# A change to a kernel

A Trainium2 kernel in raw Bass. Each change is traced through the code before it is run; then its result is given, and at the end why.

## The inputs

From the reference program:

~~~python
D_MODEL = 1024
BATCH = 1
SEQ = 256
DEPTH = 1
HEAD_DIM = 64
SWA_HEADS = 8
SWA_KV_HEADS = 2
SWA_WINDOW = 128
SWA_BLOCK = 128
RNN_WIDTH = D_MODEL
RNN_BLOCKS = 16
RNN_BLOCK_WIDTH = RNN_WIDTH // RNN_BLOCKS
RNN_CONV = 4
RGLRU_C = 8.0
MOBA_HEADS = 8
MOBA_BLOCK = 256
MOBA_TOPK = 3
NUM_BUCKETS = 32
MAX_DISTANCE = 2048
D_FF = 2816
FFN_CONV = 3
RMS_EPS = 1e-6
NEG_INF = -1e30
N_BRANCH = 3
SWA_Q = SWA_HEADS * HEAD_DIM
SWA_KV = SWA_KV_HEADS * HEAD_DIM
MOBA_W = MOBA_HEADS * HEAD_DIM
IN_WIDTHS = (SWA_Q, SWA_KV, SWA_KV, RNN_WIDTH, RNN_WIDTH, MOBA_W, MOBA_W, MOBA_W, N_BRANCH * D_MODEL)
IN_OFFSETS = tuple(sum(IN_WIDTHS[:i + 1]) for i in range(len(IN_WIDTHS) - 1))
D_IN = sum(IN_WIDTHS)
D_MIX = SWA_Q + RNN_WIDTH + MOBA_W
DEPTH_2 = 2
MEM_LEN = 256
CONV_D = D_MODEL
CONV_K = 31
N_HEADS = 8
V_DIM = 2 * HEAD_DIM
QK_D = N_HEADS * 2 * HEAD_DIM
ATTN_D = N_HEADS * V_DIM
Q_BLOCK = 128
N_BUCKETS = 32
MAX_DISTANCE_2 = 128
POOL_WINDOWS = (2, 4, 8, 16)
X_HEADS = 4
def setup_inputs(seed=0):
    out = dict(first_inputs(seed))
    for name, value in second_inputs(seed + 1).items():
        if name != "x":
            out[name + "_2"] = value
    return out
def setup_inputs(seed=0):
    import zlib
    import numpy as np
    out = dict(_drawn_inputs(seed))
    spreads = {}
    factors = {'norm_mix': 5.022,
     'norm_ffn': 2.702,
     'qnorm_a': 8.0,
     'knorm_a': 8.0,
     'sinks': 8.0,
     'rnn_conv_b': 7.56,
     'rnn_gate_a_b': 8.0,
     'rnn_gate_x_b': 8.0,
     'qnorm_c': 8.0,
     'knorm_c': 8.0,
     'ffn_conv_b': 6.599,
     'conv_dw_b_2': 2.894,
     'conv_ln_b_2': 6.385,
     'attn_lam_2': 5.036}
    for name, (base, spread) in spreads.items():
        noise = np.random.default_rng([zlib.crc32(name.encode()), seed]).standard_normal(out[name].shape)
        drawn = base * np.exp(spread * noise) if base else spread * noise
        out[name] = __import__('jax').numpy.asarray(drawn.astype(out[name].dtype))
    for name, factor in factors.items():
        out[name] = (out[name] * factor).astype(out[name].dtype)
    return out
~~~

## The kernel

This version passes the check below. Parts that the changes do not touch are left out, as marked.

~~~python
import math
from contextlib import ExitStack
import concourse.bass as bass
from concourse import mybir
F32 = mybir.dt.float32
F32R = mybir.dt.float32r
ALU = mybir.AluOpType
ACT = mybir.ActivationFunctionType
AX_X = mybir.AxisListType.X
P = 128
T = 256
TT = T // P
D = 1024
NF = D // P
DFF = 2816
HD = 64
LINE = 384
ROWS = P * (LINE + 1)
# ... lines 19 to 21 left out
CONV_K = 31
RNN_K = 4
FFN_K = 3
LAYERS = 2
UNIT_KT = 4
COLS = 256
# ... lines 28 to 33 stand in the diff
W_IN_1 = dict(qa=(0, 512), ka=(512, 128), va=(640, 128), xr=(768, 1024), yr=(1792, 1024), qc=(2816, 512),
              kc=(3328, 512), vc=(3840, 512), g=(4352, 3072))
W_IN_2 = dict(a=0, gt=1024, q=2048, k=3072, v=4096, pool=5120, gates=6144)
COL = {}
ROW_TILES = []
def _layout():
    def tile(parts):
        base = sum(n for n, _ in ROW_TILES)
        at = 0
# ... lines 43 to 61 left out
def plan(stop=None):
    S = []
    units = []
    readers = {}
    stat = [0]
# ... lines 67 to 70 left out
    def add(kind, **k):
        S.append((kind, k))
    def gemm(w, col, kts, x, evac, ft0=0, form="F", cols=COLS, side=(), src=None, **k):
# ... lines 74 to 77 left out
        for j in range(n):
            nk = min(per, kts - j * per)
            u = dict(k, n=len(units), w=w, col=col, kt0=j * per, nkt=nk, x=x, ft0=ft0, form=form, cols=cols,
                     pair=p["id"], first=j == 0, last=j == n - 1, src=src)
# ... lines 82 to 91 left out
    def order():
        seen, last, splits, raw = {}, None, [], []
        for kind, k in S:
            if k.get("s") is not None and k["s"] not in seen:
                seen[k["s"]] = last
                last = k["s"]
# ... lines 98 to 110 left out
    def split(buf, gen, src, fts=NF, ft0=0, **k):
# ... lines 112 to 136 left out
    def x_stats(key):
        flush_residual()
        s = new_stat()
        for p in range(4):
            add("square", key=key, src="x", p=p, v=xv[0])
        add("stat", key=key, s=s)
        add("rstd", key=key, s=s, out="RX")
# ... lines 144 to 178 left out
    def done(tag):
        return stop == tag
    def residual(key, form, **k):
        xv[0] += 1
        pending.append(dict(key=key, form=form, v=xv[0], **k))
# ... lines 184 to 201 left out
    first_mods, behind = [], []
    for n in range(3, NF):
        first, second, sums = mod_vector(n, initial, 2 * n)
        first_mods += [first, on_pe.pop(0), second] + behind
        behind = [sums]
    first_mods += on_pe + behind + [("mod_sum", dict(first=0, count=2 * NF, s=initial))]
# ... lines 208 to 213 stand in the diff
        add("bias_rows", which=i)
# ... lines 215 to 221 stand in the diff
    waiting, normed = [], []
    def qk_units(name, n, dst, gain):
        for j in range(n):
            s = new_stat()
            normed.append(s)
            b = len(normed) % 2
            k = dict(dst=dst, ft=2 * j, b=b, before=normed[-3] if len(normed) > 2 else None)
# ... lines 229 to 234 left out
            waiting.append(dict(dst=dst, ft=2 * j, gain=gain, s=s, b=b))
# ... lines 236 to 283 left out
    def mod_slots(chunks):
        slots, behind = [], []
        for n in chunks:
            s = new_stat()
            first, second, sums = mod_vector(n, s, 0)
# ... lines 289 to 302 left out
    first = len(moba) * 3 // 7
# ... lines 304 to 338 left out
        key = f"l{l}f{i}"
# ... lines 340 to 356 left out
    def z2(l, name, j, evac, form="F", **k):
        gemm("w_in_2", W_IN_2[name] + j * COLS, NF, ("H", f"l{l}m"), evac, form=form, l=l, **k)
    def mixer(l):
        key = f"l{l}m"
# ... lines 361 to 366 left out
        def keys_values():
            add("rstd_cols", key=key, s=new_stat())
            for j in range(4):
                z2(l, "k", j, "evac_scaled", dst="k", ft=2 * j, by=1.0)
            add("hankel", which=2, l=l, after=("unit", readers["HID"]))
            for j in range(4):
                z2(l, "v", j, "evac_v2", form="T", dst="v", c0=j * COLS)
            z2(l, "q", 0, "evac_scaled", dst="q", ft=0, by=HD ** -0.5)
# ... lines 375 to 381 stand in the diff
                add("window", l=l, g=g, gen=key + "p", after=after, s=new_stat())
            inputs(2)
            query(1)
            window(3)
            inputs(0)
            window(2)
            query(2)
            window(1)
# ... lines 390 to 406 left out
        last = collect(merge_attention)
# ... lines 408 to 436 left out
        key, mem = f"l{l}c", f"l{l}cm"
# ... lines 438 to 478 left out
def build(nc, a, out, scratch, marks, final, stop=None):
    steps, splits, raws, stat_before = plan(stop)
    ctx = ExitStack()
    sb = lambda name, shape, dt=F32: ctx.enter_context(nc.sbuf_tensor(name, shape, dt))
    RAWB = sb("raw_weights", [P, RAW, UNIT_KT, COLS])
    WH, WL = sb("weights_hi", [P, SPLIT, UNIT_KT, COLS], F32R), sb("weights_lo", [P, SPLIT, UNIT_KT, COLS], F32R)
    X, Y = sb("x_res", [P, NF, T]), sb("y", [P, NF, T])
    SQ = sb("squares", [P, NF, T])
    RX, RY, RQ = sb("rstd_x", [P, T]), sb("rstd_y", [P, T]), sb("rstd_q", [P, 2, T])
    RT = sb("rstd_tok", [P, TT])
    ASQ = sb("small_squares", [P, 2, 2, T])
    CT = sb("param_cols", [P, NCOLS])
    HALFB = sb("half_gate_bias", [P, 2 * NF])
    MODC = sb("mod_cols", [P, 48])
    ACC = sb("mod_partial", [P, 2, COLS])
    CC, SP4, QG = sb("silu_c", [P, NF]), sb("softplus4", [P, NF]), sb("qk_gains", [P, 4])
    ONES, IDENT, HEADS = (sb(n, [P, P]) for n in ("ones", "ident", "headsum"))
    EPS = sb("eps", [P, 4])
    LAM, SINK = sb("neg_lam", [P, LAYERS]), sb("neg_sinks", [P, 8])
    NM, DEN, RD, ES = sb("neg_max", [P, 4]), sb("den", [P, 4]), sb("rden", [P, 4]), sb("sink_exp", [P, 4])
    HH, HL = sb("h_hi", [P, NF, T], F32R), sb("h_lo", [P, NF, T], F32R)
    def overlay(**shapes):
        with ExitStack() as c:
            return {n: c.enter_context(nc.sbuf_tensor(n, *(s if isinstance(s, tuple) else (s,)), F32)
                                       if not isinstance(s, tuple) else nc.sbuf_tensor(n, s[0], s[1]))
# ... lines 504 to 519 left out
                  win=[P, 4, T + P])
    o_c = overlay(mh=([P, NF, T], R), ml=([P, NF, T], R), xq=[P, NF, T], xk=[P, NF, T], xv=[P, TT, D],
                  e3=[P, 2, 2, T], pt3=[P, 2 * 512], memt=[P, TT, D], memf=[P, NF, T],
                  msq=[P, NF, T], rm=[P, T])
    o_o = overlay(otok=[P, TT, D])
    o_b1["bt1"] = o_b1["rg"][:, 0]
    RT8 = sb("adapt_gain", [P, NF])
# ... lines 527 to 534 stand in the diff
    STAT = PB[:, 3, :]
    TURN = PB[:, 2, :]
    PV = PB[:, 2, :]
    names = [f"raw_landed{i}" for i in range(RAW)] + [
        "consts_in", "ident_in", "x_in", "bias_in", "small_in", "windows_in", "hankel_in", "line_out", "bias_rows", "mem_in", "rows_in", "blocks_in", "y_out",
        "weights_rounded", "weights_rest", "gemm_done", "act_drain", "vec_drain", "act_norm", "vec_norm", "pe_norm",
        "act_attn", "vec_attn", "pe_attn", "act_rnn", "vec_rnn", "pe_rnn", "act_ffn", "vec_ffn", "act_split",
        "vec_split", "act_conv", "vec_conv", "hidden_rest", "vec_mod", "c_in", "rows_in2", "act_gelu", "vec_gelu", "pe_mod", "act_setup", "vec_setup",
        "pe_setup", "pool_setup"]
    sems = {n: ctx.enter_context(nc.semaphore(n)) for n in names}
    count = {}
    def up(name, reached=None, by=1):
        count[name] = count.get(name, 0) + by
        if reached is not None:
            marks[reached] = (name, count[name])
        return count[name]
    def mark(reached, name):
        marks[reached] = (name, count[name])
    def at(*reached):
        assert reached in marks or not final, reached
        return marks.get(reached, (None, 1))[1]
    def done(reached):
        assert reached in marks or not final, reached
        name, value = marks.get(reached, (names[0], 1))
        return sems[name], value
# ... lines 560 to 566 left out
    BUF = {"x": X, "y": Y, "qa": o_b1["qa"], "ka": o_b1["ka"], "qc": o_b1["qc"], "kc": o_b1["kc"], "va": o_b1["va"],
           "vc": o_b1["vc"], "XC": o_b1["xc"], "q": o_m["q"], "k": o_m["k"], "v": o_m["v"], "xq": o_c["xq"],
           "xk": o_c["xk"], "xv": o_c["xv"], "memf": o_c["memf"], "pt": o_m["pu"][:].rearrange("p f t -> p (f t)").rearrange("p (b d) -> p b d", b=TT), "TMP": o_m["tmp2"],
           }
    def col(name, i=0, n=1):
        return CT[:, COL[name][0] + i:COL[name][0] + i + n]
# ... lines 573 to 579 stand in the diff
        wide = buf[:, i].rearrange("p k n -> p (k n)").rearrange("p (k n) -> p k n", n=u["cols"])
        return wide[:, 0:u["nkt"], :]
    def att(cfg, i):
        if cfg in ("swa", "moba"):
            q, k, v = (o_b1["qa"], o_b1["ka"], o_b1["va"]) if cfg == "swa" else (o_b1["qc"], o_b1["kc"], o_b1["vc"])
            kt = i // 2 if cfg == "swa" else i
            vcol = (lambda m: (i // 2) * HD) if cfg == "swa" else (lambda m: (2 * i + m) * HD)
            return dict(maps=2, q=[q[64 * m:64 * m + 64, i, :] for m in (0, 1)],
# ... lines 588 to 599 left out
        return dict(maps=1, q=[[q[:, 2 * i + f, :] for f in (0, 1)]], k=[[k[:, 2 * i + f, :] for f in (0, 1)]],
                    v=[[v[:, b, (2 * i + f) * P:(2 * i + f + 1) * P] for b in (0, 1)] for f in (0, 1)],
                    hank=None, E=o_c["e3"], PT=o_c["pt3"], o=q[:, 2 * i:2 * i + 2, :], causal=False, pack="cross",
                    hname=None)
# ... lines 604 to 610 left out
        src, f, gen = k["src"], k["f"], k["gen"]
# ... lines 612 to 630 left out
    def _(sp):
# ... lines 632 to 634 left out
        src = {"norm_mix": a["norm_mix"], "norm_ffn": a["norm_ffn"], "b_mod": a["b_mod"],
               "rnn_conv_w": a["rnn_conv_w"], "rnn_conv_b": a["rnn_conv_b"], "gate_a_b": a["rnn_gate_a_b"],
               "gate_x_b": a["rnn_gate_x_b"], "lambda": a["rnn_lambda"], "ffn_conv_w": a["ffn_conv_w"],
               "ffn_conv_b": a["ffn_conv_b"]}
# ... lines 639 to 643 left out
        def load_rows(tiles, sem, mark):
            for i in tiles:
                for name, at_, n in ROW_TILES[i][1]:
# ... lines 647 to 653 left out
                    first = used.get(name, 0)
# ... lines 655 to 658 left out
        for u in raws:
# ... lines 660 to 678 left out
            dst = RAWB[:, r % RAW, 0:u["nkt"], :] if u["src"] == "dup" else unit_of(RAWB, r % RAW, u)
            sem = f"raw_landed{r % RAW}"
            if u["src"] == "dup":
                for g in range(4):
                    c = u["col"] + (g // 2) * HD
                    sp.dma_start(dst[:, :, g * HD:(g + 1) * HD], w[:, :, c:c + HD]).then_inc(sems[sem], 16)
                    up(sem, ("landed", r), by=16)
            else:
                sp.dma_start(dst, w[:, :, u["col"]:u["col"] + u["cols"]]).then_inc(sems[sem], 16)
                up(sem, ("landed", r), by=16)
        sp.wait_ge(sems["act_setup"], at("otok"))
# ... lines 690 to 692 left out
    def _(pe):
        state = dict(att=None, scores=None)
        def stat_free(s):
            if stat_before.get(s) is not None:
                pe.wait_ge(*done(("stat_read", stat_before[s])))
        def pe_unit(u):
            xh, xl = xbuf(*u["x"])
# ... lines 700 to 710 stand in the diff
                    f = u["ft0"] + u["kt0"] + kt
# ... lines 712 to 719 stand in the diff
                        else:
                            mm = pe.matmul(ps[:, c, 0:u["cols"]], x[:, f, c * P:(c + 1) * P],
                                           unit_of(w, m, u)[:, kt, :], start=start, stop=stop_)
            mm.then_inc(sems["gemm_done"], 1)
            up("gemm_done", ("unit", u["n"]))
        def pe_window(k):
            ps, u, g = STAT.rearrange("p (a t) -> p a t", a=2), BUF["pt"], k["g"]
            stat_free(k["s"])
            pe.wait_ge(*done(("tm", "pt", k["l"], g * COLS)))
# ... lines 729 to 733 left out
            mm.then_inc(sems["pe_norm"], 1)
            up("pe_norm", ("stat", k["s"]))
        def pe_params(k):
# ... lines 737 to 739 left out
            else:
                pe.wait_ge(sems["rows_in2"], at("rows2"))
                pe.wait_ge(sems["act_setup"], at("lines_read"))
# ... lines 743 to 747 left out
        def pe_turn_x(k):
# ... lines 749 to 755 left out
        def pe_mod(u):
            if u["by"] == "vector":
                return
            pe.wait_ge(*done(("landed", u["raw"])))
            pe.wait_ge(sems["vec_setup"], at("cc"))
# ... lines 761 to 764 left out
            mm.then_inc(sems["pe_mod"], 1)
            up("pe_mod", ("free", u["raw"]))
            mark(("mod_cols", u["s"]), "pe_mod")
        def pe_mod_col(k):
            stat_free(k["s"])
            pe.wait_ge(sems["vec_mod"], at("mod_partial", k["turn"]))
            for i in range(2):
                mm = pe.matmul(STAT[:, k["at"] + i:k["at"] + i + 1], ACC[:, k["turn"] % 2, i * P:(i + 1) * P],
                               ONES[:, 0:1], start=True, stop=True)
            mm.then_inc(sems["pe_mod"], 1)
            up("pe_mod", ("mod_added", k["turn"]))
            mark(("mod_cols", k["s"]), "pe_mod")
# ... lines 777 to 782 stand in the diff
                               start=True, stop=True)
            mm.then_inc(sems["pe_setup"], 1)
            up("pe_setup", ("lines_ps",))
        def pe_stat(k):
            squares = o_c["msq"] if k["key"].endswith("cm") else SQ
            stat_free(k["s"])
            pe.wait_ge(sems["vec_setup"], at("ones"))
            for f in range(NF):
                pe.wait_ge(sems["act_norm"], at("sq", k["key"], f // 2))
# ... lines 792 to 797 stand in the diff
            pe.wait_ge(sems["act_drain"], at("sqy", k["s"], k["c"]))
            for f in (2 * k["c"], 2 * k["c"] + 1):
                mm = pe.matmul(STAT[:, 0:T], ONES[:], SQ[:, f, :], start=f == 0, stop=f == NF - 1)
            mm.then_inc(sems["pe_norm"], 1)
            up("pe_norm", ("stat", k["s"]) if k["c"] == 3 else None)
        def pe_rstd_cols(k):
            stat_free(k["s"])
            src = o_c["rm"] if k["key"].endswith("cm") else RX
            pe.wait_ge(sems["act_norm"], at("rstd", k["key"]))
            for t in range(TT):
                mm = pe.transpose(STAT[:, t * P:(t + 1) * P], src[:, t * P:(t + 1) * P], IDENT[:])
            mm.then_inc(sems["pe_norm"], 1)
            up("pe_norm", ("rt_ps", k["s"]))
        def pe_qk_norm(k):
            stat_free(k["s"])
            pe.wait_ge(sems["act_drain"], at("asq", k["dst"], k["ft"]))
            pe.wait_ge(sems["consts_in"], at("consts"))
            mm = pe.matmul(STAT[:, :], HEADS[:], ASQ[:, k["b"]].rearrange("p a t -> p (a t)"), start=True, stop=True)
            mm.then_inc(sems["pe_norm"], 1)
            up("pe_norm", ("stat", k["s"]))
        def pe_scores(k):
# ... lines 819 to 825 left out
                pe.wait_ge(sems["act_setup"], at("lines_read"))
            state["scores"] = (k["cfg"], k["i"])
            if k["cfg"] in ("swa", "moba"):
                pe.wait_ge(sems["vec_norm"], at("qk", "qa" if k["cfg"] == "swa" else "qc", k["i"] // 2 * 2))
                pe.wait_ge(sems["vec_norm"], at("qk", "ka", 0))
            elif k["cfg"][:4] == "diff":
                pe.wait_ge(sems["vec_drain"], at("fm", "q", int(k["cfg"][-1]), k["i"] // 2 * 2))
            else:
                pe.wait_ge(sems["vec_drain"], at("fm", "xq", int(k["cfg"][-1]), 2 * k["i"]))
                pe.wait_ge(sems["vec_drain"], at("fm", "xk", int(k["cfg"][-1]), 6))
            for qt in range(2):
                nk = P * (qt + 1) if c["causal"] else T
                for m in range(c["maps"]):
                    ps = scores_at(c, qt, m, nk)
# ... lines 840 to 905 left out
            mm.then_inc(sems["pe_norm"], 1)
# ... lines 907 to 912 left out
            mm.then_inc(sems["pe_norm"], 1)
            up("pe_norm", ("stat", k["s"]))
        def pe_mem_turn(k):
# ... lines 916 to 920 left out
            for half in range(2):
                if half:
                    pe.wait_ge(sems["vec_norm"], at("memf", f"l{k['l']}", 0))
# ... lines 924 to 928 left out
                mm.then_inc(sems["pe_norm"], 1)
                up("pe_norm", ("mem_ps", k["l"], half))
        def pe_finish(k):
            pe.wait_ge(sems["vec_norm"], at("x", last_x, 3))
            for p in last_pairs:
                pe.wait_ge(sems["act_drain"], at("evac", p))
            for t in range(TT):
                for f in range(NF):
# ... lines 937 to 943 stand in the diff
        for kind, k in steps:
            if kind in parts:
                parts[kind](k)
    @block.scalar
    def _(act):
        state = dict(rq=None)
        def hi(m):
# ... lines 951 to 953 left out
            act.wait_ge(*done(("landed", u["raw"])))
            if m >= SPLIT:
                act.wait_ge(sems["gemm_done"], at("unit", splits[m - SPLIT]["n"]))
            act.copy(unit_of(WH, m % SPLIT, u), unit_of(RAWB, u["raw"] % RAW, u)).then_inc(sems["weights_rounded"], 1)
            up("weights_rounded", ("rounded", m))
        def rstd(dst, src, scale, eps, sem, name, s):
            act.activation(dst, src, ACT.Ln, bias=EPS[:, eps:eps + 1], scale=scale).then_inc(sems[sem], 1)
            act.wait_ge(sems[sem], up(sem, ("stat_read", s)))
            act.activation(dst, dst, ACT.Exp, scale=-0.5).then_inc(sems[sem], 1)
            up(sem, name)
        def act_setup(k):
            act.wait_ge(sems["c_in"], at("c_in"))
            act.activation(o_set["sgc"][:], o_set["c_cols"][:], ACT.Tanh, scale=0.5).then_inc(sems["act_setup"], 1)
            act.wait_ge(sems["act_setup"], up("act_setup", ("c_tanh",)))
        def act_params(k):
# ... lines 969 to 971 left out
                act.copy(CT[:, at_:at_ + n], PBF[:, i * P:i * P + n]).then_inc(sems["act_setup"], 1)
                act.wait_ge(sems["act_setup"], up("act_setup", ("cols", k["part"])))
            if k["part"] == 0:
                act.activation(o_set["spt"][:, 0, :], col("lambda", 0, 8), ACT.Abs).then_inc(sems["act_setup"], 1)
                act.wait_ge(sems["act_setup"], up("act_setup"))
                act.activation(o_set["spt"][:, 0, :], o_set["spt"][:, 0, :], ACT.Exp, scale=-1.0).then_inc(sems["act_setup"], 1)
                act.wait_ge(sems["act_setup"], up("act_setup", ("sp_exp",)))
                act.mul(HALFB[:, 0:8], col("gate_a_b", 0, 8), 0.5).then_inc(sems["act_setup"], 1)
                act.wait_ge(sems["act_setup"], up("act_setup"))
                act.mul(HALFB[:, 8:16], col("gate_x_b", 0, 8), 0.5).then_inc(sems["act_setup"], 1)
                act.wait_ge(sems["act_setup"], up("act_setup", ("half_bias",)))
                act.wait_ge(sems["vec_setup"], at("lam_sum"))
                act.activation(o_set["lams"][:], o_set["lams"][:], ACT.Exp).then_inc(sems["act_setup"], 1)
                act.wait_ge(sems["act_setup"], up("act_setup", ("lam_exp",)))
        def act_bias(k):
            act.wait_ge(sems["pe_setup"], at("lines_ps"))
            for i in range(3):
                act.copy(o_set["lines"][:, i, :], PB[0:8, i, 0:LINE]).then_inc(sems["act_setup"], 1)
                act.wait_ge(sems["act_setup"], up("act_setup", ("lines_read",)))
        def act_log_exp(k):
            act.preload_act_table_set("natural_log_exp_and_others")
        def act_square(k):
            p = k["p"]
            of_x = k["src"] == "x"
            squares = SQ if of_x else o_c["msq"]
            act.wait_ge(*done(("x", k["v"], p) if of_x else ("memf", k["key"][:2], p // 2)))
            act.activation(squares[:, 2 * p:2 * p + 2, :], BUF[k["src"]][:, 2 * p:2 * p + 2, :],
                           ACT.Square).then_inc(sems["act_norm"], 1)
            up("act_norm", ("sq", k["key"], p))
        def act_rstd(k):
# ... lines 1002 to 1007 stand in the diff
                if k["after"] is not None:
                    act.wait_ge(sems["gemm_done"], at("unit", k["after"]))
                act.activation(HH[:, f, :], Y[:, f, :], ACT.Identity, bias=MODC[:, 8 * k["shift"] + f:8 * k["shift"] + f + 1]).then_inc(sems["act_split"], 1)
                up("act_split", ("split_hi", "H", k["key"], f))
        def act_split(k):
            h = xbuf(k["buf"], k["gen"])[0]
            f = k["f"]
            act.wait_ge(*done(ready_of(k)))
            if k["after"] is not None:
                act.wait_ge(sems["gemm_done"], at("unit", k["after"]))
            src = source(k)
            c = k.get("col")
            scale = 0.5 if k.get("half") else 1.0
            act.activation(h[:, k["ft0"] + f, :], src, ACT.Copy, scale=col(c[0], c[1] + f) if c else scale).then_inc(sems["act_split"], 1)
            up("act_split", ("split_hi", k["buf"], k["gen"], k["ft0"] + f))
        def act_evac_y(k):
            act.wait_ge(sems["gemm_done"], at("unit", k["last_unit"]))
            ft = k["ft"]
            if k["sq"] is None:
                act.copy(Y[:, ft:ft + 2, :], slot(k["id"])).then_inc(sems["act_drain"], 1)
                up("act_drain", ("evac", k["id"]))
                mark(("y", k["yk"], ft // 2), "act_drain")
                return
            act.activation(SQ[:, ft:ft + 2, :], slot(k["id"]), ACT.Square).then_inc(sems["act_drain"], 1)
            up("act_drain", ("sqy", k["sq"], ft // 2))
            for i in range(2):
                act.activation(Y[:, ft + i, :], slot(k["id"])[:, i, :], ACT.Copy,
                               scale=col(k["gain"][0], k["gain"][1] + ft + i)).then_inc(sems["act_drain"], 1)
                up("act_drain", ("evac", k["id"]))
            mark(("y", k["yk"], ft // 2), "act_drain")
        def act_evac_qk(k):
            act.wait_ge(sems["gemm_done"], at("unit", k["last_unit"]))
            b = k["b"]
            if k["before"] is not None:
                act.wait_ge(sems["pe_norm"], at("stat", k["before"]))
            act.activation(ASQ[:, b], slot(k["id"]), ACT.Square).then_inc(sems["act_drain"], 1)
            up("act_drain")
            mark(("asq", k["dst"], k["ft"]), "act_drain")
        def act_qk_norm(k):
            act.wait_ge(sems["pe_norm"], at("stat", k["s"]))
            if state["rq"] is not None:
                act.wait_ge(*done(state["rq"]))
            rstd(RQ[:].rearrange("p a t -> p (a t)"), STAT[:, :], 1.0 / HD, 0, "act_norm", ("rstd_q", k["s"]), k["s"])
# ... lines 1051 to 1057 stand in the diff
            c = att(k["cfg"], k["i"])
            act.wait_ge(sems["vec_attn"], at("max", k["cfg"], k["i"]))
            for qt in range(2):
                nk = P * (qt + 1) if c["causal"] else T
                for m in range(c["maps"]):
                    j = 2 * qt + m
                    logits = scores_at(c, qt, m, nk) if c["maps"] == 1 else c["E"][:, qt, m, 0:nk]
                    act.activation(c["E"][:, qt, m, 0:nk], logits, ACT.Exp, bias=NM[:, j:j + 1], accum_out=DEN[:, j:j + 1]).then_inc(sems["act_attn"], 1)
                    up("act_attn", ("exps", k["cfg"], k["i"]))
            if k["cfg"] == "swa":
                act.activation(ES[:], ES[:], ACT.Exp).then_inc(sems["act_attn"], 1)
                up("act_attn", ("sink_exp", k["cfg"], k["i"]))
        def act_turn(k):
# ... lines 1071 to 1073 left out
            act.copy(c["PT"][:, m * n:(m + 1) * n], TURN[:, 0:n]).then_inc(sems["act_attn"], 1)
# ... lines 1075 to 1095 left out
            act.copy(Y[:, s, :], slot(k["id"])).then_inc(sems["act_drain"], 1)
            up("act_drain")
            act.activation(SQ[:, s, :], slot(k["id"]), ACT.Square).then_inc(sems["act_drain"], 1)
# ... lines 1099 to 1104 left out
        def act_rnn_gate(k):
            f = k["f"]
            act.wait_ge(sems["pe_rnn"], at("gates", f))
            act.wait_ge(sems["act_setup"], at("half_bias"))
            if f >= 2:
                act.wait_ge(sems["vec_rnn"], at("m2", f - 2))
            for g in range(2):
                act.activation(o_b1["rg"][:, f % 2, g, :], STAT[:, g * T:(g + 1) * T], ACT.Tanh, scale=0.5,
                               bias=HALFB[:, 8 * g + f:8 * g + f + 1]).then_inc(sems["act_rnn"], 1)
# ... lines 1114 to 1123 left out
        def act_rnn_sqrt(k):
            for h in range(2):
                s = slice(4 * h, 4 * h + 4)
                act.wait_ge(sems["vec_rnn"], at("m2", 4 * h + 3))
                act.activation(o_b1["s_all"][:, s, :], o_b1["s_all"][:, s, :], ACT.Sqrt,
                               scale=0.25).then_inc(sems["act_rnn"], 1)
# ... lines 1130 to 1136 left out
            act.activation(gt, slot(k["id"]), ACT.Tanh, scale=0.5).then_inc(sems["act_drain"], 1)
# ... lines 1138 to 1143 left out
            act.wait_ge(sems["vec_drain"], at("evac", k["id"] - 1))
            act.activation(gt, gt, ACT.Tanh, scale=0.5).then_inc(sems["act_drain"], 1)
# ... lines 1146 to 1151 left out
        def act_up1(k):
# ... lines 1153 to 1159 left out
            act.copy(o_f1["up"][:, v, :, FFN_K - 1:], slot(k["id"])).then_inc(sems["act_drain"], 1)
# ... lines 1161 to 1163 left out
            for i in range(2):
                f = 22 * v + 2 * j + i
                act.activation(o_f1["uc"][:, j % 2, v, i, :], slot(k["id"])[:, i, :], ACT.Identity,
                               scale=col("ffn_conv_w", 44 * (FFN_K - 1) + f),
                               bias=col("ffn_conv_b", f)).then_inc(sems["act_drain"], 1)
# ... lines 1169 to 1183 left out
            act.wait_ge(sems["pe_norm"], at("stat", k["s"]))
# ... lines 1185 to 1190 left out
        def act_cln_var(k):
            act.wait_ge(sems["pe_norm"], at("stat", k["s"]))
            rstd(RY[:], STAT[:, 0:T], 1.0 / D, 1, "act_conv", ("cln_rstd", k["l"]), k["s"])
        def act_cln_out(k):
# ... lines 1195 to 1197 left out
            act.activation(Y[:, s, :], o_m["tmp2"][:, s, :], ACT.Tanh, scale=0.5).then_inc(sems["act_conv"], 1)
            up("act_conv", ("cln_tanh", l, p))
        def act_window(k):
            f = 2 * k["g"]
            act.wait_ge(sems["pe_norm"], at("stat", k["s"]))
            if k["after"] is not None:
                act.wait_ge(sems["gemm_done"], at("unit", k["after"]))
            act.copy(o_m["gh2"][:, f:f + 2, :], STAT.rearrange("p (a t) -> p a t", a=2)).then_inc(sems["act_split"], 1)
            up("act_split", ("split_hi", "G", k["gen"], f))
        def act_evac_pool_w(k):
            l, g = k["l"], k["g"]
            act.wait_ge(sems["gemm_done"], at("unit", k["last_unit"]))
            for i in range(2):
                f = 2 * g + i
                act.activation(o_m["gh2"][:, f, :], slot(k["id"])[:, i, :], ACT.Copy, scale=col(f"pscale{l}", f)).then_inc(sems["act_split"], 1)
                up("act_split", ("split_hi", "G", f"l{l}mq", f))
        def act_finish(k):
# ... lines 1215 to 1221 stand in the diff
                     rnn_sqrt=act_rnn_sqrt, evac_gate=act_evac_gate, evac_branch=act_gate_tanh, evac_glu=act_gate_tanh, evac_ffn_val=act_ffn_val, evac_up1=act_up1,
                     hid_split=act_hid_split, conv31=act_conv31, cln_mean=act_cln_mean, cln_var=act_cln_var,
                     cln_out=act_cln_out, window=act_window, evac_pool_w=act_evac_pool_w, finish=act_finish)
        for kind, k in steps:
            if kind == "presplit":
                hi(k["m"])
            if kind == "unit":
# ... lines 1229 to 1232 left out
    def _(dve):
        def lo(m):
# ... lines 1235 to 1238 left out
            dve.tensor_tensor(unit_of(WL, m % SPLIT, u), unit_of(RAWB, u["raw"] % RAW, u), unit_of(WH, m % SPLIT, u), ALU.subtract).then_inc(sems["weights_rest"], 1)
            up("weights_rest", ("rest", m))
            mark(("free", u["raw"]), "weights_rest")
        def vec_setup(k):
            V = "vec_setup"
            dve.wait_ge(sems["act_setup"], at("c_tanh"))
            sg = o_set["sgc"][:]
            dve.scalar_tensor_tensor(out=sg, in0=sg, scalar=1.0, in1=o_set["c_cols"][:], op0=ALU.add, op1=ALU.mult).then_inc(sems["vec_setup"], 1)
            dve.wait_ge(sems["vec_setup"], up("vec_setup"))
            dve.tensor_scalar(CC[:], sg, 0.5, None, ALU.mult).then_inc(sems["vec_setup"], 1)
            dve.wait_ge(sems["vec_setup"], up("vec_setup", ("cc",)))
            dve.memset(ONES[:], 1.0).then_inc(sems["vec_setup"], 1)
            dve.wait_ge(sems["vec_setup"], up("vec_setup", ("ones",)))
            dve.memset(EPS[:, 0:1], RMS_EPS).then_inc(sems["vec_setup"], 1)
            dve.wait_ge(sems["vec_setup"], up("vec_setup"))
            dve.memset(EPS[:, 1:2], LN_EPS).then_inc(sems["vec_setup"], 1)
            dve.wait_ge(sems["vec_setup"], up("vec_setup", ("eps",)))
            dve.memset(o_set["relb"][32:33, :], 1.0).then_inc(sems["vec_setup"], 1)
            dve.wait_ge(sems["vec_setup"], up("vec_setup", ("relb",)))
            dve.wait_ge(sems["small_in"], at("small"))
            dve.tensor_scalar(SINK[:], o_set["sinks_in"][:], -1.0, None, ALU.mult).then_inc(sems["vec_setup"], 1)
            dve.wait_ge(sems["vec_setup"], up("vec_setup"))
            lam = o_set["lamb"][:].rearrange("p (a two d) -> p a two d", two=2, d=HD)
            dve.tensor_tensor(o_set["lamp"][:], lam[:, :, 0, :], lam[:, :, 1, :], ALU.mult).then_inc(sems["vec_setup"], 1)
            dve.wait_ge(sems["vec_setup"], up("vec_setup"))
            dve.tensor_reduce(o_set["lams"][:], o_set["lamp"][:], AX_X, ALU.add).then_inc(sems["vec_setup"], 1)
            dve.wait_ge(sems["vec_setup"], up("vec_setup", ("lam_sum",)))
# ... lines 1266 to 1269 left out
                dve.tensor_copy(X[:, 2 * p:2 * p + 2, :].rearrange("p f t -> p (f t)"), GPF[:, 2 * p * T:(2 * p + 2) * T]).then_inc(sems["vec_setup"], 1)
                dve.wait_ge(sems["vec_setup"], up("vec_setup", ("x", 0, p)))
            dve.wait_ge(sems["act_setup"], at("sp_exp"))
            e, y, y2, s, t = (o_set["spt"][:, i, :] for i in range(5))
            dve.tensor_scalar(y, e, 2.0, None, ALU.add).then_inc(sems["vec_setup"], 1)
            dve.wait_ge(sems["vec_setup"], up("vec_setup"))
            dve.reciprocal(y, y).then_inc(sems["vec_setup"], 1)
            dve.wait_ge(sems["vec_setup"], up("vec_setup"))
            dve.tensor_tensor(y, y, e, ALU.mult).then_inc(sems["vec_setup"], 1)
            dve.wait_ge(sems["vec_setup"], up("vec_setup"))
            dve.tensor_tensor(y2, y, y, ALU.mult).then_inc(sems["vec_setup"], 1)
            dve.wait_ge(sems["vec_setup"], up("vec_setup"))
            dve.memset(s, 1.0 / 21).then_inc(sems["vec_setup"], 1)
            dve.wait_ge(sems["vec_setup"], up("vec_setup"))
            for n in range(19, 0, -2):
                dve.tensor_tensor(s, s, y2, ALU.mult).then_inc(sems["vec_setup"], 1)
                dve.wait_ge(sems["vec_setup"], up("vec_setup"))
                dve.tensor_scalar(s, s, 1.0 / n, None, ALU.add).then_inc(sems["vec_setup"], 1)
                dve.wait_ge(sems["vec_setup"], up("vec_setup"))
            dve.tensor_tensor(s, s, y, ALU.mult).then_inc(sems["vec_setup"], 1)
            dve.wait_ge(sems["vec_setup"], up("vec_setup"))
            dve.tensor_scalar(t, col("lambda", 0, 8), -1.0, 0.0, ALU.mult, ALU.max).then_inc(sems["vec_setup"], 1)
            dve.wait_ge(sems["vec_setup"], up("vec_setup"))
            dve.scalar_tensor_tensor(out=s, in0=s, scalar=2.0, in1=t, op0=ALU.mult, op1=ALU.add).then_inc(sems["vec_setup"], 1)
# ... lines 1294 to 1315 left out
        def vec_mod(u):
# ... lines 1317 to 1322 left out
            for kt in range(UNIT_KT):
                c = CC[:, u["kt0"] + kt:u["kt0"] + kt + 1]
                if kt == 0 and u["half"] == 0:
                    dve.tensor_scalar(acc, raw[:, kt, :], c, None, ALU.mult).then_inc(sems["vec_mod"], 1)
# ... lines 1327 to 1331 left out
        def vec_mod_sum(k):
            s = slice(k["first"], k["first"] + k["count"])
            dve.wait_ge(sems["pe_mod"], at("mod_cols", k["s"]))
            dve.wait_ge(sems["act_setup"], at("cols", 0))
            dve.tensor_tensor(MODC[:, s], STAT[:, 0:k["count"]], col("b_mod", k["first"], k["count"]), ALU.add).then_inc(sems["vec_mod"], 1)
            dve.wait_ge(sems["vec_mod"], up("vec_mod", ("stat_read", k["s"])))
        def vec_adapt(k):
            V = "vec_norm"
            a8 = RT8[:]
            dve.tensor_scalar(a8, MODC[:, 8 * k["scale"]:8 * k["scale"] + 8], 1.0, None, ALU.add).then_inc(sems["vec_norm"], 1)
            dve.wait_ge(sems["vec_norm"], up("vec_norm"))
            dve.tensor_tensor(a8, a8, col(k["norm"], 0, 8), ALU.mult).then_inc(sems["vec_norm"], 1)
            dve.wait_ge(sems["vec_norm"], up("vec_norm"))
            dve.wait_ge(sems["act_norm"], at("rstd", k["rstd"]))
            dve.wait_ge(sems["line_out"], at("lines_out"))
# ... lines 1347 to 1357 stand in the diff
            src = source(k)
            c = k.get("col")
            dve.wait_ge(sems["act_split"], at("split_hi", k["buf"], k["gen"], d))
            if c or k.get("half"):
                ins = dve.scalar_tensor_tensor(out=l_[:, d, :], in0=src, scalar=col(c[0], c[1] + f) if c else 0.5,
                                               in1=h[:, d, :], op0=ALU.mult, op1=ALU.subtract)
# ... lines 1364 to 1367 left out
        def vec_scaled_y(k):
# ... lines 1369 to 1373 left out
            dve.wait_ge(sems["act_norm"], at("rstd", k["key"] + "y"))
            dve.tensor_tensor(Y[:, s, :], Y[:, s, :], bc(RY[:]), ALU.mult).then_inc(sems["vec_norm"], 1)
# ... lines 1376 to 1391 left out
        def vec_rstd_cols(k):
            dve.wait_ge(sems["pe_norm"], at("rt_ps", k["s"]))
            dve.tensor_copy(RT[:], STAT.rearrange("p (t q) -> p t q", q=P)[:, 0:TT, 0]).then_inc(sems["vec_norm"], 1)
            dve.wait_ge(sems["vec_norm"], up("vec_norm", ("stat_read", k["s"])))
        def vec_evac_qk(k):
            dve.wait_ge(sems["act_drain"], at("asq", k["dst"], k["ft"]))
            dve.tensor_copy(BUF[k["dst"]][:, k["ft"]:k["ft"] + 2, :], slot(k["id"])).then_inc(sems["vec_drain"], 1)
            up("vec_drain", ("evac", k["id"]))
            mark(("qk_raw", k["dst"], k["ft"]), "vec_drain")
        def vec_qk_norm(k):
            d = BUF[k["dst"]][:, k["ft"]:k["ft"] + 2, :]
            dve.wait_ge(sems["act_norm"], at("rstd_q", k["s"]))
            dve.wait_ge(sems["vec_drain"], at("qk_raw", k["dst"], k["ft"]))
            dve.scalar_tensor_tensor(out=d, in0=d, scalar=QG[:, k["gain"]:k["gain"] + 1], in1=RQ[:], op0=ALU.mult, op1=ALU.mult).then_inc(sems["vec_norm"], 1)
            up("vec_norm", ("rq_read", k["s"]))
            mark(("qk", k["dst"], k["ft"]), "vec_norm")
        def vec_scaled(k):
            dve.wait_ge(sems["gemm_done"], at("unit", k["last_unit"]))
            dve.wait_ge(sems["act_norm"], at("rstd", k["x"][1]))
            dve.scalar_tensor_tensor(out=BUF[k["dst"]][:, k["ft"]:k["ft"] + 2, :], in0=slot(k["id"]), scalar=k["by"], in1=bc((o_c["rm"] if k["x"][0] == "M" else RX)[:]), op0=ALU.mult, op1=ALU.mult).then_inc(sems["vec_drain"], 1)
            up("vec_drain", ("evac", k["id"]))
            mark(("fm", k["dst"], k["l"], k["ft"]), "vec_drain")
# ... lines 1414 to 1420 stand in the diff
                mark(("tm", k["dst"], k["l"], c), "vec_drain")
        def vec_softmax(k):
            V, c = "vec_attn", att(k["cfg"], k["i"])
            M = c["maps"]
            dve.wait_ge(sems["pe_attn"], at("scores", k["cfg"], k["i"]))
            if M == 2:
# ... lines 1427 to 1536 left out
        def vec_rnn_mult(k):
            f = k["f"]
            t, sq, av = o_b1["s_all"][:, f, :], o_b1["rg"][:, f % 2, 0, :], o_b1["xr"][:, f, 0:T]
# ... lines 1540 to 1651 left out
        def vec_conv31(k):
            l = k["l"]
            pair = (k["f"], k["f"] + 1)
            added = {}
            dve.wait_ge(sems["act_conv"], at("conv0", l, k["f"] + 1))
            for j in range(1 + k["part"] * CONV_TAPS, 1 + (k["part"] + 1) * CONV_TAPS):
                for f in pair:
# ... lines 1659 to 1662 left out
                    dve.scalar_tensor_tensor(out=Y[:, f, :], in0=o_m["zp"][:, f, j:j + T], scalar=col(f"dw{l}", 8 * j + f), in1=Y[:, f, :], op0=ALU.mult, op1=ALU.add).then_inc(sems["vec_conv"], 1)
                    added[f] = up("vec_conv", ("conv_part", l, f, k["part"]))
            mark(("conv", l), "vec_conv")
        def vec_window(k):
            f = 2 * k["g"]
            dve.wait_ge(sems["act_split"], at("split_hi", "G", k["gen"], f))
            dve.tensor_tensor(o_m["gl2"][:, f:f + 2, :], STAT.rearrange("p (a t) -> p a t", a=2), o_m["gh2"][:, f:f + 2, :], ALU.subtract).then_inc(sems["vec_split"], 1)
            up("vec_split", ("split", "G", k["gen"], f))
            mark(("split", "G", k["gen"], f + 1), "vec_split")
            mark(("stat_read", k["s"]), "vec_split")
        def vec_pool_w(k):
            l, g = k["l"], k["g"]
            dve.wait_ge(sems["gemm_done"], at("unit", k["last_unit"]))
            for i in range(2):
                f = 2 * g + i
                dve.wait_ge(sems["act_split"], at("split_hi", "G", f"l{l}mq", f))
                dve.scalar_tensor_tensor(out=o_m["gl2"][:, f, :], in0=slot(k["id"])[:, i, :], scalar=col(f"pscale{l}", f), in1=o_m["gh2"][:, f, :], op0=ALU.mult, op1=ALU.subtract).then_inc(sems["vec_split"], 1)
                up("vec_split", ("split", "G", f"l{l}mq", f))
            mark(("evac", k["id"]), "vec_split")
        def vec_cln_mean(k):
            dve.wait_ge(sems["act_conv"], at("mu", k["l"]))
            dve.wait_ge(sems["vec_conv"], at("conv", k["l"]))
            dve.tensor_tensor(Y[:], Y[:], bc(RY[:], NF), ALU.subtract).then_inc(sems["vec_conv"], 1)
            dve.wait_ge(sems["vec_conv"], up("vec_conv", ("centred", k["l"])))
        def vec_cln_out(k):
# ... lines 1688 to 1690 left out
            dve.tensor_tensor(Y[:, s, :], Y[:, s, :], bc(RY[:]), ALU.mult).then_inc(sems["vec_conv"], 1)
# ... lines 1692 to 1701 left out
        def vec_mem_turn(k):
            for half in range(2):
                dve.wait_ge(sems["pe_norm"], at("mem_ps", k["l"], half))
                dve.tensor_copy(o_c["memf"][:, 4 * half:4 * half + 4, :].rearrange("p f t -> p (f t)"), PBF[:, 0:1024]).then_inc(sems["vec_norm"], 1)
                up("vec_norm", ("memf", f"l{k['l']}", half))
        parts = dict(setup=vec_setup, params=vec_params, turn_x=vec_turn_x, mod=vec_mod, mod_sum=vec_mod_sum, adapt=vec_adapt, split=vec_split,
# ... lines 1708 to 1722 left out
    def _(pool):
# ... lines 1724 to 1739 left out
        def pool_bias_rows(k):
# ... lines 1741 to 1743 left out
            dst = bass.AP(tensor=scratch.tensor, offset=3 * 8 * LINE + i * 8 * ROWS, ap=[[ROWS, 8], [LINE + 1, P], [1, LINE]])
            pool.dma_start(dst, src).then_inc(sems["bias_rows"], 16)
            up("bias_rows", ("bias_rows",), by=16)
        def pool_hankel(k):
# ... lines 1748 to 1751 left out
            dst = o_m["hank2"] if k["which"] == 2 else o_b1["hank1"]
# ... lines 1753 to 1780 left out
        parts = dict(setup=pool_setup, bias=pool_bias, bias_rows=pool_bias_rows, hankel=pool_hankel, mem_load=pool_mem_load, hid_split=pool_hid_split, pads1=pool_blocks)
# ... lines 1782 to 1827 left out
~~~

## The check

Each version is built for the chip and then run in the instruction-level simulator with its race detector on. The run must end, and the outputs must be finite and agree with the reference within bounds. A version can fail by a data race, a semaphore race, a deadlock, NaN or inf, wrong values, a read of memory that it has not written, or a refusal by the build. The simulator fills memory that was never written with NaN and refuses most reads of bytes that still belong to an earlier tile.

## Change 1, to the kernel above

~~~diff
--- before.py
+++ after.py
@@ -28,6 +28,7 @@
 RAW = 6
 SPLIT = 4
 AHEAD = SPLIT - 1
+RING = 4
 CONV_PARTS = 10
 CONV_TAPS = (CONV_K - 1) // CONV_PARTS
 NEG = -1e30
@@ -208,6 +209,11 @@
     S += first_mods[:8]
     add("params", part=0)
     add("turn_x")
+    for p in range(4):
+        add("square", key="b1x", src="x", p=p, v=0)
+    add("x_stat")
+    add("log_exp")
+    add("x_rstd")
     S += first_mods[8:16]
     add("bias")
     for i in range(3):
@@ -215,7 +221,6 @@
     S += first_mods[16:]
     for m in range(AHEAD):
         add("presplit", m=m)
-    x_stats("b1x")
     add("adapt", key="b1h", rstd="b1x", shift=0, scale=1, norm="norm_mix", after=None, v=0)
     def z1(name, j, evac, form="F", cols=COLS, **k):
         gemm("w_in", W_IN_1[name][0] + j * COLS, NF, ("H", "b1h"), evac, form=form, cols=cols, **k)
@@ -375,7 +380,8 @@
         def queries_pool():
             after = readers.get("G")
             def inputs(j):
-                z2(l, "pool", j, "evac_v2", form="T", cols=2 * COLS, dst="pt", c0=j * COLS)
+                for c in (j, j + 1):
+                    z2(l, "pool", c, "evac_v2", form="T", dst="pt", c0=c * COLS)
             def query(j):
                 z2(l, "q", j, "evac_scaled", dst="q", ft=2 * j, by=HD ** -0.5)
             def window(g):
@@ -527,8 +533,8 @@
     MGS = {"b1": SQ[:], "m": o_m["pu"][:]}
     last_x = max([k["v"] for kind, k in steps if kind == "residual"], default=0)
     n_pairs = 1 + max([k["id"] for kind, k in steps if kind.startswith("evac")], default=-1)
-    last_pairs = [p for p in (n_pairs - 2, n_pairs - 1) if p >= 0]
-    GP = ctx.enter_context(nc.psum_tensor("gemm_ps", [P, 2, 2, 512], F32))
+    last_pairs = range(n_pairs - RING, n_pairs)
+    GP = ctx.enter_context(nc.psum_tensor("gemm_ps", [P, RING, 2, COLS], F32))
     PB = ctx.enter_context(nc.psum_tensor("misc_ps", [P, 4, 512], F32))
     GPF = GP[:].rearrange("p a b c -> p (a b c)")
     PBF = PB[:].rearrange("p a b -> p (a b)")
@@ -573,7 +579,7 @@
     def bc(ap, n=2):
         return ap.unsqueeze(1).to_broadcast([P, n, T])
     def slot(pid):
-        return GP[:, pid % 2, :, 0:T]
+        return GP[:, pid % RING]
     def unit_of(buf, i, u):
         if u["cols"] <= COLS:
             return buf[:, i, 0:u["nkt"], 0:u["cols"]]
@@ -700,11 +706,11 @@
             m = u["m"] % SPLIT
             pe.wait_ge(sems["weights_rest"], at("rest", u["m"]))
             if u["first"]:
-                if u["pair"] >= 2:
-                    pe.wait_ge(*done(("evac", u["pair"] - 2)))
+                if u["pair"] >= RING:
+                    pe.wait_ge(*done(("evac", u["pair"] - RING)))
                 else:
                     pe.wait_ge(sems["vec_setup"], at("x", 0, 3))
-            ps = GP[:, u["pair"] % 2, :, :]
+            ps = slot(u["pair"])
             tiles = u["cols"] // P if u["form"] == "F" else TT
             for kt in range(u["nkt"]):
                 for c in range(tiles):
@@ -712,8 +718,8 @@
                     if c == 0:
                         pe.wait_ge(*done(("split", *u["x"], f)))
                     for n, (w, x) in enumerate(((WH, xh), (WH, xl), (WL, xh))):
-                        start = u["first"] and kt == 0 and n == 0
-                        stop_ = u["last"] and kt == u["nkt"] - 1 and n == 2
+                        start = u["first"] and kt == 0 and n == 0 and c == 0
+                        stop_ = u["last"] and kt == u["nkt"] - 1 and n == 2 and c == tiles - 1
                         if u["form"] == "F":
                             mm = pe.matmul(ps[:, c, 0:T], w[:, m, kt, c * P:(c + 1) * P], x[:, f, :],
                                            start=start, stop=stop_)
@@ -777,6 +783,7 @@
         def pe_bias(k):
             pe.wait_ge(sems["bias_in"], at("bias_in"))
             pe.wait_ge(sems["vec_setup"], at("relb"))
+            pe.wait_ge(sems["act_norm"], at("rstd", "b1x"))
             pe.wait_ge(sems["act_setup"], at("cols", 0))
             for i in range(3):
                 mm = pe.matmul(PB[0:8, i, 0:LINE], o_set["relb"][:, 8 * i:8 * i + 8], o_set["onehot"][:, i, :],
@@ -792,6 +799,13 @@
                 mm = pe.matmul(STAT[:, 0:T], ONES[:], squares[:, f, :], start=f == 0, stop=f == NF - 1)
             mm.then_inc(sems["pe_norm"], 1)
             up("pe_norm", ("stat", k["s"]))
+        def pe_x_stat(k):
+            pe.wait_ge(sems["vec_setup"], at("ones"))
+            for f in range(NF):
+                pe.wait_ge(sems["act_norm"], at("sq", "b1x", f // 2))
+                mm = pe.matmul(TURN[:, 0:T], ONES[:], SQ[:, f, :], start=f == 0, stop=f == NF - 1)
+            mm.then_inc(sems["pe_norm"], 1)
+            up("pe_norm", ("x_stat",))
         def pe_ystat(k):
             if k["c"] == 0:
                 stat_free(k["s"])
@@ -937,7 +951,7 @@
                     mm = pe.transpose(GPF[:, t * D + f * P:t * D + (f + 1) * P], X[:, f, t * P:(t + 1) * P], IDENT[:])
             mm.then_inc(sems["pe_setup"], 1)
             up("pe_setup", ("out_ps",))
-        parts = dict(unit=pe_unit, window=pe_window, params=pe_params, turn_x=pe_turn_x, mod=pe_mod, mod_col=pe_mod_col, bias=pe_bias, stat=pe_stat, ystat=pe_ystat,
+        parts = dict(unit=pe_unit, window=pe_window, params=pe_params, turn_x=pe_turn_x, mod=pe_mod, mod_col=pe_mod_col, bias=pe_bias, stat=pe_stat, x_stat=pe_x_stat, ystat=pe_ystat,
                      rstd_cols=pe_rstd_cols, qk_norm=pe_qk_norm, scores=pe_scores, turn=pe_turn, pv=pe_pv,
                      subln=pe_subln, rnn_gate=pe_rnn_gate, cln_mean=pe_cln_mean, cln_var=pe_cln_var,
                      mem_turn=pe_mem_turn, finish=pe_finish)
@@ -1002,6 +1016,13 @@
             act.wait_ge(sems["pe_norm"], at("stat", k["s"]))
             rstd({"RX": RX, "RY": RY, "RM": o_c["rm"]}[k["out"]][:], STAT[:, 0:T], 1.0 / D, 0, "act_norm",
                  ("rstd", k["key"]), k["s"])
+        def act_x_rstd(k):
+            act.wait_ge(sems["pe_norm"], at("x_stat"))
+            act.wait_ge(sems["vec_setup"], at("eps"))
+            act.activation(RX[:], TURN[:, 0:T], ACT.Ln, bias=EPS[:, 0:1], scale=1.0 / D).then_inc(sems["act_norm"], 1)
+            act.wait_ge(sems["act_norm"], up("act_norm"))
+            act.activation(RX[:], RX[:], ACT.Exp, scale=-0.5).then_inc(sems["act_norm"], 1)
+            up("act_norm", ("rstd", "b1x"))
         def act_adapt(k):
             for f in range(NF):
                 act.wait_ge(sems["vec_norm"], at("adapted", k["key"], f))
@@ -1051,7 +1072,7 @@
             state["rq"] = ("rq_read", k["s"])
         def act_evac_v1(k):
             act.wait_ge(sems["gemm_done"], at("unit", k["last_unit"]))
-            act.copy(BUF[k["dst"]][:, :, k["c0"]:k["c0"] + k["cols"]], GP[:, k["id"] % 2, :, 0:k["cols"]]).then_inc(sems["act_drain"], 1)
+            act.copy(BUF[k["dst"]][:, :, k["c0"]:k["c0"] + k["cols"]], slot(k["id"])[:, :, 0:k["cols"]]).then_inc(sems["act_drain"], 1)
             up("act_drain", ("evac", k["id"]))
             mark(("tm", k["dst"], 0), "act_drain")
         def act_softmax(k):
@@ -1215,7 +1236,7 @@
             act.wait_ge(sems["pe_setup"], at("out_ps"))
             act.copy(o_o["otok"][:].rearrange("p t d -> p (t d)"), GPF).then_inc(sems["act_setup"], 1)
             act.wait_ge(sems["act_setup"], up("act_setup", ("otok",)))
-        parts = dict(setup=act_setup, params=act_params, bias=act_bias, log_exp=act_log_exp, square=act_square, rstd=act_rstd, adapt=act_adapt,
+        parts = dict(setup=act_setup, params=act_params, bias=act_bias, log_exp=act_log_exp, square=act_square, x_rstd=act_x_rstd, rstd=act_rstd, adapt=act_adapt,
                      split=act_split, evac_y=act_evac_y, evac_qk=act_evac_qk, qk_norm=act_qk_norm,
                      evac_v1=act_evac_v1, softmax=act_softmax, turn=act_turn, pv=act_pv, subln=act_subln,
                      evac_xr=act_evac_xr, evac_yr=act_evac_yr, gelu=act_gelu, rnn_gate=act_rnn_gate, rnn_in=act_rnn_in,
@@ -1347,11 +1368,13 @@
             for f in range(NF):
                 dve.scalar_tensor_tensor(out=Y[:, f, :], in0=X[:, f, :], scalar=a8[:, f:f + 1], in1=RX[:], op0=ALU.mult, op1=ALU.mult).then_inc(sems["vec_norm"], 1)
                 up("vec_norm", ("adapted", k["key"], f))
-            for f in range(NF):
-                dve.wait_ge(sems["act_split"], at("split_hi", "H", k["key"], f))
-                c = 8 * k["shift"] + f
-                dve.scalar_tensor_tensor(out=HL[:, f, :], in0=Y[:, f, :], scalar=MODC[:, c:c + 1], in1=HH[:, f, :], op0=ALU.add, op1=ALU.subtract).then_inc(sems["vec_norm"], 1)
-                up("vec_norm", ("split", "H", k["key"], f))
+                for g in ((f - 1,) if f < NF - 1 else (f - 1, f)):
+                    if g < 0:
+                        continue
+                    dve.wait_ge(sems["act_split"], at("split_hi", "H", k["key"], g))
+                    c = 8 * k["shift"] + g
+                    dve.scalar_tensor_tensor(out=HL[:, g, :], in0=Y[:, g, :], scalar=MODC[:, c:c + 1], in1=HH[:, g, :], op0=ALU.add, op1=ALU.subtract).then_inc(sems["vec_norm"], 1)
+                    up("vec_norm", ("split", "H", k["key"], g))
         def vec_split(k):
             h, l_ = xbuf(k["buf"], k["gen"])
             f, d = k["f"], k["ft0"] + k["f"]
@@ -1414,7 +1437,7 @@
         def vec_v2(k):
             dve.wait_ge(sems["gemm_done"], at("unit", k["last_unit"]))
             for t in range(TT):
-                dve.tensor_scalar(BUF[k["dst"]][:, t, k["c0"]:k["c0"] + k["cols"]], GP[:, k["id"] % 2, t, 0:k["cols"]], RT[:, t:t + 1], None, ALU.mult).then_inc(sems["vec_drain"], 1)
+                dve.tensor_scalar(BUF[k["dst"]][:, t, k["c0"]:k["c0"] + k["cols"]], slot(k["id"])[:, t, 0:k["cols"]], RT[:, t:t + 1], None, ALU.mult).then_inc(sems["vec_drain"], 1)
                 up("vec_drain", ("evac", k["id"]))
             mark(("tm", k["dst"], k["l"]), "vec_drain")
             for c in range(k["c0"], k["c0"] + k["cols"], COLS):
~~~

### Trace

1. Hunks, in order.
- `RING = 4`: new constant.
- Plan: four `square` steps with `v=0`, then `x_stat`, `log_exp`, `x_rstd`, placed after `turn_x`. They touch SQ, TURN (PB bank 2), RX, `act_norm`, `pe_norm`.
- Plan: `x_stats("b1x")` removed.
- `inputs(j)`: one 512-column gemm becomes two of 256.
- `GP` becomes `[P, 4, 2, 256]`; `last_pairs` covers four pairs; `slot` is `GP[:, pid % RING]`.
- `pe_unit`: wait distance 4; `start` only at `c == 0`, `stop_` only at the last tile.
- `pe_bias`: extra wait on `act_norm`.
- `pe_x_stat`, `act_x_rstd` and their table entries.
- `act_evac_v1` and `vec_v2` read through `slot`.
- `vec_adapt`: its two loops are interleaved.

2. PSUM space. Old GP: 2·2·512·4 = 8192 bytes per partition, 4 banks. New: 4·2·256·4 = 8192 bytes. PB is another 4 banks, so the total stays 8. An old slot spanned two banks, one for each `c`. A new slot is 2 KiB, one bank, with `c=0` at columns 0–255 and `c=1` at 256–511. `GPF` still has 2048 columns, so the transposes of `pe_finish` land as before.

3. Can the two halves destroy each other's sums? First trip: kt=0, c=0, n=0 has `start`, which clears the bank's bits; n=1 and n=2 add. Then c=1, n=0 has no `start`: its columns' bits are clear, so it overwrites, then adds. In kt=1 every bit is set and all matmuls add. At the last kt, only c=1, n=2 carries `stop_`. The Trainium skill's PSUM page gives exactly this idiom: `first_mm` only on the first matmul issued in the bank, with disjoint columns. With `tiles` = 1 (128 columns, form F) c=0 is both ends. Closed.

4. Slot reuse. Pairs 0–3 wait on `at("x", 0, 3)`, the last read of GPF by `turn_x`. Pair 4 waits on `("evac", 0)`, same slot. A middle pair, 9, uses slot 1 and waits on pair 5. This closes on `done(("evac", u["pair"] - RING))`. Some buffers outside PSUM that an evacuation fills have their own waits, some of them in lines left out.

5. `last_pairs`: `pe_finish` waits on `act_drain` with `at("evac", p)`, so all four pairs must be marked under `act_drain`. A 1024-wide final projection in 256-column gemms gives four pairs, and `evac_y` marks `evac` on `act_drain`. The emitting lines are left out; nothing printed contradicts this.

6. Pool inputs. `inputs(2)` emits c=2,3, then `inputs(0)` emits c=0,1. Each marks `("tm", "pt", l, c*COLS)` by the trip `range(c0, c0+256, 256)`. `window(3)` waits on 768 and `window(2)` on 512, both from `inputs(2)`; `window(1)` on 256 from `inputs(0)`. Columns run from `W_IN_2["pool"] + c*COLS`, the same weights. No 512-wide read of a 256-wide half remains in the printed lines.

7. Early statistic: who writes the operands? X by `("x", 0, p)`, which `act_square` waits on; ONES by `at("ones")`; EPS by `at("eps")`. SQ pairs are awaited one by one through `("sq", "b1x", f // 2)`. RX is written by Ln, waited, then Exp, marked `("rstd", "b1x")`, which `vec_adapt` waits on. No `s` is present, so STAT, held by the initial modulation columns, is untouched and `order()` ignores these steps.

8. Is PB bank 2 free at `pe_x_stat`? The parameter copies read PBF on ScalarE, each followed by a wait, before the squares in ScalarE's program; PE waits for the squares. Afterwards `pe_bias` writes `PB[0:8, 2, ...]` and waits on `at("rstd", "b1x")`, past the Ln read. The second parameter part waits on `lines_read`. The intervening modulation matmuls write STAT, bank 3. Closed.

9. Could the early steps deadlock? PE issues `turn_x` before `x_stat`; VectorE copies X; ScalarE squares after its part-0 parameters; PE then sums. No awaited event printed lies behind `x_rstd` on its producer. `log_exp` loads the set holding both Ln and Exp. The removed `x_stats` also flushed pending residuals, but at this point `xv` is 0.

10. `vec_adapt`: f=0 emits adapted 0 and skips g=-1; f=1 emits adapted 1, then awaits `split_hi` 0, which needs only adapted 0; f=7 handles g=6 and 7. Marks are recorded at each `up`, so values follow the new order. VectorE's read of Y[g] is ordered through ScalarE's wait on `adapted`. No cycle.

11. Does one bank per slot put two engines in one bank? Candidates are evacuations that both ScalarE and VectorE read.
- `evac_qk`: ScalarE squares the whole slot; VectorE waits on `asq` first. Ordered.
- `evac_y`: ScalarE only. `vec_v2`, `vec_scaled`: VectorE only.
- `evac_pool_w`: ScalarE runs `for i in range(2)` over `slot(k["id"])[:, i, :]`, incrementing `act_split` after each. VectorE runs `vec_pool_w`, waiting for `at("split_hi", "G", f"l{l}mq", f)`, then reading `in0=slot(k["id"])[:, i, :]`.

12. Follow the last for g=0, with `act_split` at N beforehand. ScalarE i=0 reads columns 0–255 and makes it N+1. VectorE's wait for f=0 is N+1, so its i=0 read starts. ScalarE has no wait between its trips, so its i=1 read of columns 256–511 starts in the same interval. Nothing orders these two. Before the change they lay in banks 2s and 2s+1. Now `slot` puts both in bank s, all quadrants.

13. Is a read against a read harmless? The skill's PSUM page says no: ScalarE-read with VectorE-read on one bank × quadrant raises `PSUM_COLLISION`, disjoint columns included, and returns wrong data. VectorE's i=1 read waits for ScalarE's i=1, so only the first pairing is exposed, four times per layer. Whether the race detector flags two reads is not shown by the code.

14. Whether other evacuations (the gate and up forms) are read by two engines rests on lines left out.

15. Weighing: accumulation, ring, early statistic and interleaving close. The one printed fault is ScalarE's second read in `evac_pool_w` beside VectorE's first read in `vec_pool_w`, in one bank with no wait. Data are disjoint and read-only, so a checker comparing only conflicting bytes would let it through. The forecast is a PSUM bank conflict, with real doubt over read pairs.

Verdict before the run: it fails with a data race (chance of passing: 45 in 100).

### Result

The version failed with a data race.

~~~text
PsumBankConflict: PSUM bank conflict (core 0): DVE READ(gemm_ps) and the earlier Activation READ(gemm_ps) both use PSUM bank 2, partitions 0-31, and nothing orders them: the earlier instruction is Activation instruction #680 and engine DVE is only synchronized with Activation instructions through #679.
Prior Instruction I-24942 : ACT Activation out=[dt.float32r@gh2_set+1792:[[2048, 128], [1, 256]]] in=[dt.float32@gemm_ps_set+1280:[[2048, 128], [1, 256]], 0, dt.float32@param_cols_set+403:[[1014, 128], [1, 1]], 0] func=ActivationFunctionType.Copy  update:S[act_split]++1
Current Instruction I-29979 : DVE TensorScalarPtr wait:S[act_split]>=61 out=[dt.float32r@gl2_set+1536:[[2048, 128], [1, 256]]] in=[dt.float32@gemm_ps_set+1024:[[2048, 128], [1, 256]], dt.float32@param_cols_set+402:[[1014, 128], [1, 1]], dt.float32r@gh2_set+1536:[[2048, 128], [1, 256]]] op0=AluOpType.mult reverse0=False op1=AluOpType.subtract reverse1=False apply_transpose=False is_tensor_scalar_addr=False is_scalar_tensor_tensor=True is_tensor_tensor_scan=False negate_second_output=False  update:S[vec_split]++1
~~~

## Trying a fix

Step 12 found it. Message: Activation #680 reads gemm_ps+1280, slot 2's `i = 1`, writing gh2+1792, f=7. The VectorE instruction reads gemm_ps+1024, its `i = 0`, f=6, after `act_split` 61, which orders it only through #679. VectorE must wait for f=7.

~~~diff
--- before.py
+++ after.py
@@ -1699,5 +1699,5 @@
             for i in range(2):
                 f = 2 * g + i
-                dve.wait_ge(sems["act_split"], at("split_hi", "G", f"l{l}mq", f))
+                dve.wait_ge(sems["act_split"], at("split_hi", "G", f"l{l}mq", 2 * g + 1))
                 dve.scalar_tensor_tensor(out=o_m["gl2"][:, f, :], in0=slot(k["id"])[:, i, :], scalar=col(f"pscale{l}", f), in1=o_m["gh2"][:, f, :], op0=ALU.mult, op1=ALU.subtract).then_inc(sems["vec_split"], 1)
                 up("vec_split", ("split", "G", f"l{l}mq", f))
~~~

Both VectorE reads now start after ScalarE's second read of the slot, so the bank has one reader at a time. ScalarE's two reads wait for nothing between them, so no cycle arises, and no count or space changes. The remaining risk is another two-engine evacuation, perhaps among the gate, GLU or feed-forward forms, whose deciding lines are left out; a later bank conflict could have been hidden. Chance of passing: 77 in 100.

The patched version passed the check.

The run confirms that waiting for `2 * g + 1` removes the conflict and that no later one stops the check; the patched version was not run on a chip. The patch cures the fault. It gives up only the overlap of VectorE's `i = 0` read with ScalarE's `i = 1` read. The forecast's remaining risk rested on left-out lines.

## Why change 1 failed

The deciding rule is in the Trainium skill's PSUM page and in the message: two engines may not use one bank and quadrant unordered, reads against reads and disjoint columns included. Before the change the halves lay 512 columns apart, in two banks, and that protected the same two loops. The page measured error 1004 and wrong read data on trn2, so a chip that overlapped the two reads would be harmed (not run).

The trace in hindsight. Steps 11 to 13 decided it and hold: they name both loops, the missing wait and the bank shared by the halves. The result settles the doubt of steps 13 and 15: the detector does flag two reads, so step 15's "a checker comparing only conflicting bytes would let it through" stands as a conditional but does not describe this checker. The recounts hold: 8192 bytes of `GP` before and after, four 2 KiB slots, waits 768, 512 and 256. Steps 5 and 14 rest on left-out lines, and step 4 partly; the run of the patched version raised no fault there in the simulator. Step 13's "four times per layer" assumes four `g`, whose emitting lines are left out.

To carry over. When a PSUM slot is repacked so that two halves share a bank, check every pair of engines that evacuates it half by half: a wait for the first half alone no longer keeps the engines apart while the other engine still has the second half to read, even if both only read. A wait for the last half does.
